# A change to a kernel

A Trainium2 kernel in raw Bass. Each change is traced through the code before it is run; then its result is given, and at the end why.

## The inputs

From the reference program:

~~~python
D_MODEL = 1024
BATCH = 1
SEQ = 512
DEPTH = 1
HEAD_DIM = 64
SB_HEADS = 8
SB_WIDTH = SB_HEADS * HEAD_DIM
RW_HEADS = 8
RW_WIDTH = RW_HEADS * HEAD_DIM
DECAY_LORA = 64
ICLR_LORA = 64
GATE_LORA = 160
N_BRANCHES = 2
SHIFT_WIDTH = 3 * RW_WIDTH + DECAY_LORA + ICLR_LORA + GATE_LORA
IN_COLS = 3 * SB_WIDTH + SHIFT_WIDTH + N_BRANCHES * D_MODEL
N_GROUPS = 4
EXPERTS_PER_GROUP = 8
N_EXPERTS = N_GROUPS * EXPERTS_PER_GROUP
TOP_K_IN_GROUP = 2
D_EXPERT = 512
Q_BLOCK = 128
NORM_EPS = 1e-6
GN_EPS = 64e-5
L2_EPS = 1e-12
kernel_name = 'hybrid_stickbreak_rwkv7_hmoe_block'
_drawn_inputs = setup_inputs
def setup_inputs(seed: int = 0) -> dict:
    key = jax.random.key(seed)
    ks = jax.random.split(key, 32)
    f32 = jnp.float32
    L = DEPTH
    def nrm(k, shape, scale):
        return jax.random.normal(k, shape, f32) * scale
    return {
        'x': nrm(ks[0], (BATCH, SEQ, D_MODEL), 1.0),
        'c': nrm(ks[1], (BATCH, D_MODEL), 1.0),
        'w_mod': nrm(ks[2], (L, D_MODEL, 6 * D_MODEL), 0.5 * D_MODEL ** -0.5),
        'b_mod': nrm(ks[3], (L, 6 * D_MODEL), 0.01),
        'norm_gains': 1.0 + nrm(ks[4], (L, 4, D_MODEL), 0.02),
        'w_in': nrm(ks[5], (L, D_MODEL, IN_COLS), D_MODEL ** -0.5),
        'gate_bias': nrm(ks[6], (L, N_BRANCHES * D_MODEL), 0.01),
        'shift_mu': jax.random.uniform(ks[7], (L, SHIFT_WIDTH), f32),
        'w0': nrm(ks[8], (L, RW_WIDTH), 0.5),
        'w_decay_up': nrm(ks[9], (L, DECAY_LORA, RW_WIDTH), 0.5 * DECAY_LORA ** -0.5),
        'a0': nrm(ks[10], (L, RW_WIDTH), 0.1),
        'w_iclr_up': nrm(ks[11], (L, ICLR_LORA, RW_WIDTH), ICLR_LORA ** -0.5),
        'w_gate_up': nrm(ks[12], (L, GATE_LORA, RW_WIDTH), GATE_LORA ** -0.5),
        'k_k': 0.85 + nrm(ks[13], (L, RW_WIDTH), 0.05),
        'k_a': 1.0 + nrm(ks[14], (L, RW_WIDTH), 0.05),
        'r_k': nrm(ks[15], (L, RW_HEADS, HEAD_DIM), 0.1),
        'lnx_w': 1.0 + nrm(ks[16], (L, RW_WIDTH), 0.02),
        'lnx_b': nrm(ks[17], (L, RW_WIDTH), 0.01),
        'w_o_sb': nrm(ks[18], (L, SB_WIDTH, D_MODEL), SB_WIDTH ** -0.5),
        'w_o_rw': nrm(ks[19], (L, RW_WIDTH, D_MODEL), RW_WIDTH ** -0.5),
        'w_out': nrm(ks[20], (L, D_MODEL, D_MODEL), D_MODEL ** -0.5),
        'w_group': nrm(ks[21], (L, D_MODEL, N_GROUPS), D_MODEL ** -0.5),
        'w_router': nrm(ks[22], (L, D_MODEL, N_EXPERTS), D_MODEL ** -0.5),
        'w_up1': nrm(ks[23], (L, N_EXPERTS, D_MODEL, D_EXPERT), D_MODEL ** -0.5),
        'w_up3': nrm(ks[24], (L, N_EXPERTS, D_MODEL, D_EXPERT), D_MODEL ** -0.5),
        'w_down': nrm(ks[25], (L, N_EXPERTS, D_EXPERT, D_MODEL), D_EXPERT ** -0.5),
    }
def setup_inputs(seed=0):
    import zlib
    import numpy as np
    out = dict(_drawn_inputs(seed))
    spreads = {}
    factors = {'gate_bias': 7.372, 'k_k': 4.407, 'lnx_w': 3.122, 'lnx_b': 8.0}
    for name, (base, spread) in spreads.items():
        noise = np.random.default_rng([zlib.crc32(name.encode()), seed]).standard_normal(out[name].shape)
        drawn = base * np.exp(spread * noise) if base else spread * noise
        out[name] = __import__('jax').numpy.asarray(drawn.astype(out[name].dtype))
    for name, factor in factors.items():
        out[name] = (out[name] * factor).astype(out[name].dtype)
    return out
~~~

## The kernel

This version passes the check below. Parts that the changes do not touch are left out, as marked.

~~~python
from contextlib import ExitStack
import numpy as np
import concourse.bass as bass
from concourse import mybir
F32 = mybir.dt.float32
F32R = mybir.dt.float32r
I32 = mybir.dt.int32
ALU = mybir.AluOpType
ACT = mybir.ActivationFunctionType
AX = mybir.AxisListType.X
P = 128
T = 512
D = 1024
KD = D // P
NT = T // P
W = 512
FT = W // P
HD = 64
# ... lines 19 to 21 left out
E = 32
EG = 8
NG = 4
CAP = 64
NSET = 3
LOOPED = 30
MAXO = 18
MAXB = LOOPED + MAXO + (E - LOOPED)
# ... lines 30 to 61 left out
def constants():
# ... lines 63 to 85 left out
    put("blk18", np.broadcast_to(LOOPED + np.arange(MAXO)[None, :], (P, MAXO)))
    put("dest", np.concatenate([p + P * np.arange(4)[None, :] + T * ch - NOWHERE for ch in range(2)], 1))
    put("half", p // 64)
    put("eps", np.broadcast_to(np.array([[1e-6, 64e-5, 1.0, 0.0]]), (P, 4)))
    return m
def build(nc, x, c, w_mod, b_mod, gains, w_in, gate_bias, shift_mu, w0, w_decay_up, a0, w_iclr_up, w_gate_up,
# ... lines 92 to 94 left out
    with ctx:
# ... lines 96 to 99 left out
        h2_dram = nc.dram_tensor("h2_rows", [T, D], F32, kind="Internal").ap()
        mod_dram = nc.dram_tensor("late_rows", [4, D], F32, kind="Internal").ap()
        ye_dram = nc.dram_tensor("choice_rows", [2 * T * 2, D // 2], F32, kind="Internal").ap()
        cst = sb("cst", [P, NCONST])
        par = sb("par", [P, NPAR])
        wr = sb("wr", [P, KD, NG + E])
        with (nc.sbuf_tensor("w_parts", [P, 2, 2, KD, P], F32R) as w_parts,
              nc.sbuf_tensor("between0", [P, 2 * 4096 + 3 * 2048], F32), nc.sbuf_tensor("h_upper", [P, KD, T], F32R) as h_hi,
              nc.sbuf_tensor("between1", [P, 2048], F32), nc.sbuf_tensor("h_lower", [P, KD, T], F32R) as h_lo):
# ... lines 109 to 113 left out
        hT = arena[:, 15:17, :].rearrange("p a (k t) -> p (a k) t", t=T)
        tri_r = sb("tri_r", [P, 2, P], F32R)
        prow = sb("prow", [NROW, P])
        raw = sb("raw", [P, 2, T + 1])
        PC = sb("PC", [P, FT * NCH])
        ST = sb("ST", [P, 2, FT * HD])
        SDZ = sb("SDZ", [P, 2, FT * HD])
        SD, Zs = SDZ[:, 0, :], SDZ[:, 1, :]
        SAs = sb("SAs", [P, 2, FT * HD])
        rt = sb("rt", [P, 2048 // 4])
        routf = sb("routf", [P, 16])
        idx_i = sb("idx_i", [CAP, MAXB], I32)
        dst_i = sb("dst_i", [P, MAXB], I32)
        idx_now = sb("idx_now", [CAP, NSET], I32)
        dst_now = sb("dst_now", [P, NSET], I32)
        nblk_i = sb("nblk_i", [1, 24], I32)
        ps = ctx.enter_context(nc.psum_tensor("ps", [P, 8, 512], F32))
# ... lines 131 to 134 left out
        def V(name, i=None, n=1):
            a, w = PAR[name]
            return par[:, a:a + w] if i is None else par[:, a + i:a + i + n]
# ... lines 138 to 141 left out
        eps_rms, eps_gn, one = K("eps")[:, 0:1], K("eps")[:, 1:2], K("eps")[:, 2:3]
# ... lines 143 to 168 left out
        silp = rt[:, 0:32 * KD].rearrange("p (k m) -> p k m", k=KD)
        acc_l = [raw[:, 0, 0:512], raw[:, 1, 0:512]] + [a[:, :, :].rearrange("p b n -> p (b n)") for a in (ST, SAs, SDZ)]
        acc_l += [rt[:, :], S(12, 1)[:, 1024:1536], S(12, 1)[:, 1536:2048]]
# ... lines 172 to 174 left out
        shift_wr = rt[:, 0:KD * (NG + E)].rearrange("p (k n) -> p k n", k=KD)
        shift_row = rt[:, 470:470 + NG + E]
        h2tok = S(5, 1).rearrange("p (b n) -> p b n", b=2)
        osb = raw[:, :, 1:T + 1]
        gates_rw = ring[:, 2, :].rearrange("p (k t) -> p k t", k=KD)
        gated = S(5, 1)[:, 0:1024].rearrange("p (b n) -> p b n", b=2)
        eset_up = [(ring[:, 0, :], ring[:, 1, :]), (S(8, 2), S(10, 2)), (S(0, 2), S(15, 2))]
        eset_down = [(ring[:, 2, 0:2048], ring[:, 2, 2048:4096]), (S(6, 1), S(7, 1)), (S(2, 1), S(5, 1))]
        hrow = [S(14, 1)[0:CAP, 0:D], S(14, 1)[0:CAP, D:2 * D], S(13, 1)[0:CAP, D:2 * D]]
# ... lines 184 to 191 stand in the diff
            q, o = k // 4, 512 * (k % 4)
            first, step = ((8, 2), (0, 15))[u - 1]
            return arena[:, first + q:first + q + step + 1:step, o:o + 512]
        row_out = raw[:, :, :].rearrange("p a n -> p (a n)")[:, 0:D]
        rsc = S(12, 1)
        selb = S(13, 1)[:, 0:2 * NT * MAXB].rearrange("p (c t b) -> p c t b", c=2, t=NT)
        ovb = S(13, 1)[:, 400:400 + MAXO * E].rearrange("p (m e) -> p m e", e=E)
        def rview(a, n, t):
# ... lines 200 to 206 stand in the diff
        prow_zero, rows_in, rows_turned = sem("prow_zero"), sem("rows_in"), sem("rows_turned")
        consts_in, params_in, lora_in, x_in = sem("consts_in"), sem("params_in"), sem("lora_in"), sem("x_in")
        ring_in = [sem(f"place{i}_in") for i in range(7)]
        dve_chunk = sem("dve_chunk")
        act_link, dve_link = sem("act_link"), sem("dve_link")
        acc_ready, modcol_done, modcol_ready = sem("acc_ready"), sem("modcol_done"), sem("modcol_ready")
        rstd0, xn_ready, xT_done, xT_even, xT_odd = sem("rstd0"), sem("xn_ready"), sem("xT_done"), sem("xT_even"), sem("xT_odd")
# ... lines 214 to 239 left out
        register_pass = sem("register_pass")
# ... lines 241 to 244 left out
        logit_done, gsum_ready, oh_ready, rank_done, sel_ready, idx_done, route_ready = (sem(n) for n in (
            "logit_done", "gsum_ready", "oh_ready", "rank_done", "sel_ready", "idx_done", "route_ready"))
# ... lines 247 to 249 left out
        hg_done, hg_ready, up_done, sil_ready, hid_ready, ht_done, ht_ready, down_done, yo_ready = (sem(n) for n in (
            "hg_done", "hg_ready", "up_done", "sil_ready", "hid_ready", "ht_done", "ht_ready", "down_done", "yo_ready"))
        hrow_in, yo_stored = [sem(f"hrow_in{u}") for u in range(NSET)], [sem(f"yo_stored{u}") for u in range(NSET)]
        UP_BANK, DOWN_BANK = (2, 3, 6), (4, 5, 7)
        selT_ready, none_stored = sem("selT_ready"), sem("none_stored")
        fin_first, fin_ss, fin_sum, fin_row, fin_rstd, first_ready, fin_ready = (sem(n) for n in (
            "fin_first", "fin_ss", "fin_sum", "fin_row", "fin_rstd", "first_ready", "fin_ready"))
        FIN_BANK = (6, 2, 0, 4)
# ... lines 258 to 284 left out
        before = {}
# ... lines 286 to 312 left out
        def load_expert(eng, u, m, e):
# ... lines 314 to 321 left out
            else:
                src = dn[:, bass.ds(e, 1), :, :].rearrange("p a k n -> p (a k) n")
# ... lines 324 to 334 left out
        def _(sp):
# ... lines 336 to 375 left out
            first = lambda i, m: esrc[i][:, bass.ds(2, 1), 2048 * m:2048 * m + 2048].rearrange("p a n -> p (a n)")
            first_down = dn[:, bass.ds(2, 1), :, :].rearrange("p a k n -> p (a k) n")
            sp.wait_ge(x1_ready, 2 * NT)
            for m in range(2):
                sp.dma_start(eset_up[2][0][:, 2048 * m:2048 * m + 2048], first(0, m)).then_inc(w_in_sem[2][m], 16)
# ... lines 381 to 384 left out
            for m in range(2):
                sp.dma_start(eset_up[2][1][:, 2048 * m:2048 * m + 2048], first(1, m)).then_inc(w_in_sem[2][m], 16)
            sp.dma_start(eset_down[2][1], first_down[:, 1, :]).then_inc(w_in_sem[2][2], 16)
            with sp.Fori(0, LOOPED // NSET - 1) as it:
                for u in range(NSET):
# ... lines 390 to 393 left out
                    sp.wait_ge(down_done, NSET * it + (u + 1))
# ... lines 395 to 397 left out
            with sp.If(n_over > 0):
                with sp.Fori(0, n_over) as it:
                    for u in range(NSET):
                        e = sp.value_load(nblk_i[0:1, bass.ds(NSET * it + 2 + u, 1)], min_val=0, max_val=E - 1)
                        sp.wait_ge(up_half, NSET * it + (LOOPED + u + 1 - NSET))
                        load_expert(sp, u, 0, e)
                        sp.wait_ge(up_done, NSET * it + (LOOPED + u + 1 - NSET))
                        load_expert(sp, u, 1, e)
                        sp.wait_ge(down_done, NSET * it + (LOOPED + u + 1 - NSET))
# ... lines 407 to 410 left out
            again = sp.value_load(nblk_i[0:1, 20:21], min_val=LOOPED // NSET - 1, max_val=(LOOPED + MAXO) // NSET - 1)
            for u in range(E - LOOPED):
                sp.wait_ge(up_half, NSET * again + (u + 1))
                sp.sem_inc(register_pass, 1)
                load_expert(sp, u, 0, LOOPED + u)
                sp.wait_ge(up_done, NSET * again + (u + 1))
                sp.sem_inc(register_pass, 1)
                load_expert(sp, u, 1, LOOPED + u)
# ... lines 419 to 427 stand in the diff
                    row = 2 * (T * ch + P * t)
                    sp.dma_start(fin[t][:, ch, :], ye_dram[row:row + 2 * P, :].rearrange("(p h) n -> p (h n)", h=2)).then_inc(ring_in[t], 16)
            for t in range(NT):
                sp.wait_ge(*((first_ready, t + 1) if t < NT - 1 else (fin_ready, 1)))
                sp.dma_start(out[0, P * t:P * t + P, :], fin[t][:, 1, :]).then_inc(out_stored, 16)
            sp.wait_ge(out_stored, 16 * NT)
        @block.gpsimd
        def _(pool):
# ... lines 436 to 468 left out
            nc.gpsimd.memset(none, 0.0).then_inc(hrow_zero, 1)
# ... lines 470 to 472 left out
            def gather_rows(u, index):
                nc.gpsimd.indirect_dma_start(
                    out=hrow[u], out_offset=None, in_=h2_dram, in_offset=bass.IndirectOffsetOnAxis(ap=index, axis=0),
                    bounds_check=T - 1, oob_is_err=False).then_inc(hrow_in[u], 16)
            def scatter_rows(u, index):
                nc.gpsimd.indirect_dma_start(
                    out=ye_dram, out_offset=bass.IndirectOffsetOnAxis(ap=index, axis=0), in_=yo[:, u, :], in_offset=None,
                    bounds_check=4 * T - 1, oob_is_err=False).then_inc(yo_stored[u], 16)
            for u in range(NSET):
                gather_rows(u, idx_i[:, u:u + 1])
            pool.wait_ge(route_ready, 1)
# ... lines 484 to 492 stand in the diff
                    nc.gpsimd.tensor_copy(idx_now[:, u:u + 1], idx_i[:, bass.ds(NSET * it + (NSET + u), 1)]).then_inc(idx_link, 1)
                    pool.wait_ge(idx_link, NSET * it + (u + 1))
                    pool.sem_inc(register_pass, 1)
                    gather_rows(u, idx_now[:, u:u + 1])
                    pool.wait_ge(yo_ready, NSET * it + (u + 1))
                    nc.gpsimd.tensor_copy(dst_now[:, u:u + 1], dst_i[:, bass.ds(NSET * it + u, 1)]).then_inc(dst_link, 1)
                    pool.wait_ge(dst_link, NSET * it + (u + 1))
                    pool.sem_inc(register_pass, 1)
                    scatter_rows(u, dst_now[:, u:u + 1])
            for u in range(E - LOOPED):
                pool.wait_ge(hg_done, NSET * again + (u + 1))
                pool.sem_inc(register_pass, 1)
                gather_rows(u, idx_i[:, LOOPED + MAXO + u:LOOPED + MAXO + u + 1])
            for u in range(NSET):
                pool.wait_ge(yo_ready, NSET * again + (u + 1))
                nc.gpsimd.tensor_copy(dst_now[:, u:u + 1], dst_i[:, bass.ds(NSET * again + u, 1)]).then_inc(dst_link, 1)
# ... lines 509 to 517 stand in the diff
        @block.scalar
        def _(act):
            links = [0]
            def link(ins):
                links[0] += 1
                ins.then_inc(act_link, 1)
                act.wait_ge(act_link, links[0])
# ... lines 525 to 549 left out
            for t in range(NT):
                link(A(xn[:, t, :], xin[:, t, :], ACT.Square, accum_out=V("ss", t)))
            link(A(V("ss", 0, 4), V("ss", 0, 4), ACT.Ln, scale=1.0 / D, bias=eps_rms))
            A(V("rs", 8, 4), V("ss", 0, 4), ACT.Exp, scale=-0.5).then_inc(rstd0, 1)
            act.wait_ge(mod_done, 1)
            def weight_upper(n):
# ... lines 556 to 559 left out
                A(w_parts[:, n % 2, 0, :, 0:w], chunk(name, KD)[:, :, a:a + w], ACT.Copy).then_inc(w_rounded, 1)
# ... lines 561 to 563 left out
            for k in range(KD):
# ... lines 565 to 570 left out
                A(h_hi[:, k, :], hT[:, k, :], ACT.Copy).then_inc(h_rounded, 1)
            g = 0
            def evac(dst, func, **kw):
                nonlocal g
                act.wait_ge(pa_done, g + 1)
                bank = ps[:, g % 6, 0:T]
# ... lines 577 to 580 left out
            for n in range(15):
                if n >= 2:
                    act.wait_ge(shifted, n - 1)
                evac(raw[0:32 if n == 2 else P, n % 2, 1:T + 1], ACT.Copy)
# ... lines 585 to 595 left out
            for f in range(FT):
                evac(S4(s_g)[:, f, :], ACT.Copy)
# ... lines 598 to 604 left out
            for f in range(FT):
                evac(S4(s_q)[:, f, :], ACT.Copy, scale=HD ** -0.5)
            for f in range(FT):
                evac(S4(s_ka)[:, f, :], ACT.Copy)
            act.wait_ge(tok_src, 1)
            for t in range(NT):
                evac(S4(s_va)[:, t, :], ACT.Copy)
            for n in range(0, 3 * NCH, 2):
# ... lines 613 to 616 left out
                A(dst[64:128, cc, :, :], src[:, :, 64:128], ACT.Copy).then_inc(tr_act, 1)
            act.wait_ge(lora_in, 16 * 5)
            A(tri_r[:, 0, :], K("ntri"), ACT.Copy)
            A(tri_r[:, 1, :], K("nones"), ACT.Copy).then_inc(lora_tri, 1)
# ... lines 621 to 629 left out
            def round_term(h):
                act.wait_ge(sp_masked, h + 1)
                A(sp_hi[h % 2], e_buf[h % 2], ACT.Copy).then_inc(sp_rounded, 1)
# ... lines 633 to 638 left out
            def values_out(p):
                act.wait_ge(av_all, 2 * p + 2)
                A(S4(s_q)[:, p, :], ps[:, 6, :], ACT.Copy).then_inc(ysb_ready, 1)
# ... lines 642 to 657 left out
            def w_out_of_psum(n):
# ... lines 659 to 663 left out
                A(by_parity(chk[s_W][:, n % FT]), ps[:, 0:2, 0:256].rearrange("p h (c t) -> p h c t", t=C),
                  ACT.Copy).then_inc(invw_evac, 1)
            def swap_halves(f):
                act.wait_ge(gram_evac, 3 * f + 1)
                turned = lambda i, a: by_parity(chk[i][a:a + HD, f])[:, 1 - f % 2]
                A(turned(s_XT, HD), turned(s_W, 0), ACT.Copy)
                A(turned(s_XT, 0), turned(s_W, HD), ACT.Copy).then_inc(invt_swap, 1)
            def output_evac(n):
# ... lines 672 to 674 left out
                A(osb[:, n % 2, :], ps[:, 2 + n % 2, :], ACT.Copy).then_inc(osb_evac, 1)
# ... lines 676 to 687 left out
            for b in range(4):
                act.wait_ge(hp_done, 2 * (b // 2) + 2)
                for f0 in range(2):
                    first = 4 * (b // 2) + (b + f0) % 2
                    A(tok[s_H][:, first:first + 3:2, f0::2, :],
                      ps[:, HP_BANK[b], :].rearrange("p (c f d) -> p c f d", c=2, f=FT)[:, :, f0::2, :],
                      ACT.Copy).then_inc(hp_evac, 1)
            act.wait_ge(modc_turned, 1)
            A(shift_row, ps[:, 3, P:P + NG + E], ACT.Copy)
            link(A(prow[0:32, :], ps[0:32, 3, 0:P], ACT.Copy))
# ... lines 698 to 701 left out
            for cc in range(NCH):
# ... lines 703 to 705 left out
                A(SAs[:, cc % 2, :].rearrange("p (g b v) -> p g b v", b=2, v=HD),
                  ps[:, 4:6, 256:384].rearrange("p b (g v) -> p g b v", v=HD), ACT.Copy).then_inc(sa_evac, 1)
                act.wait_ge(yc_done, cc + 1)
                for a in (0, HD):
                    A(S4(s_y)[a:a + HD, :, C * cc:C * cc + C],
                      ps[HD - a:2 * HD - a, 7 if cc % 2 else 0, 0:256].rearrange("p (f t) -> p f t", f=FT),
                      ACT.Copy).then_inc(yc_evac, 1)
# ... lines 713 to 717 left out
            for f in range(FT):
                act.wait_ge(yrw_mean, f + 1)
                A(S4(s_y2)[:, f, :], S4(s_y)[:, f, :], ACT.Square).then_inc(gn_sq, 1)
# ... lines 721 to 727 left out
            for t in range(NT):
                act.wait_ge(y_done, t + 1)
                link(A(squares[:, 0:512], ps[:, t, :], ACT.Square, accum_out=V("ss", t)))
                A(V("ss", t), V("ss", t), ACT.Identity, scale=1.0 / D, bias=eps_rms).then_inc(half_squared, 1)
            for t in range(NT):
                act.wait_ge(y_done, NT + t + 1)
                A(squares[:, 0:512], ps[:, 4 + t, :], ACT.Square, accum_out=V("ss", 4 + t)).then_inc(half_squared, 1)
                act.wait_ge(half_squared, NT + t + 1)
                link(A(V("ss", 4 + t), V("ss", 4 + t), ACT.Ln, scale=1.0 / D, bias=V("ss", t)))
                A(V("rs", 4 + t), V("ss", 4 + t), ACT.Exp, scale=-0.5).then_inc(rstd1, 1)
                act.wait_ge(x1_ready, 2 * t + 2)
                if t == NT - 1:
                    act.wait_ge(x1T_done, NT + 1)
                    A(hT[:, 0:4, P * t:P * t + P], ps[:, 2, :].rearrange("p (k t) -> p k t", k=4), ACT.Copy).then_inc(x1T_evac, 1)
                link(A(squares, x1[:, t, :], ACT.Square, accum_out=V("ss", 8 + t)))
                link(A(V("ss", 8 + t), V("ss", 8 + t), ACT.Ln, scale=1.0 / D, bias=eps_rms))
                A(V("rs", 8 + t), V("ss", 8 + t), ACT.Exp, scale=-0.5).then_inc(rstd2, 1)
                if t < NT - 1:
                    act.wait_ge(x1T_done, t + 1)
                    A(hT[:, :, P * t:P * t + P], psf[:, 1024 * (t % 2):1024 * (t % 2) + D].rearrange("p (k t) -> p k t", k=KD),
                      ACT.Copy).then_inc(x1T_evac, 1)
                act.wait_ge(rstd2, t + 1)
                if t >= 2:
                    act.wait_ge(h2_stored, 16 * t)
                link(A(h2tok[:, t % 2, :], x1[:, t, :], ACT.Copy, scale=V("rs", 8 + t)))
                act.dma_start(h2_dram[P * t:P * t + P, :], h2tok[:, t % 2, :]).then_inc(h2_stored, 16)
            act.wait_ge(oh_ready, 2)
            A(rt[:, 16:32], rt[:, 0:16], ACT.Exp)
# ... lines 756 to 763 stand in the diff
                A(sil, ps[:, UP_BANK[u], 0:256], ACT.Silu).then_inc(sil_ready, 1)
            def rows_out(u, blocks, stored):
                act.wait_ge(down_done, blocks)
                if stored is not None:
                    act.wait_ge(yo_stored[u], stored)
                A(yo[:, u, :], ps[:, DOWN_BANK[u], :], ACT.Copy).then_inc(yo_ready, 1)
            for u in range(NSET):
                silu_out(u, u + 1)
                rows_out(u, u + 1, None)
            with act.Fori(0, again) as it:
                for u in range(NSET):
# ... lines 775 to 797 stand in the diff
            links = [0]
            def link(ins):
                links[0] += 1
                ins.then_inc(dve_link, 1)
                dve.wait_ge(dve_link, links[0])
            TT, TS, STT, CP = (nc.vector.tensor_tensor, nc.vector.tensor_scalar, nc.vector.scalar_tensor_tensor,
# ... lines 804 to 811 left out
            def mod_rows_out(j):
                dve.wait_ge(mod_done, j + 1)
                CP(acc_e[:, j // 2, 512 * (j % 2):512 * (j % 2) + 512], ps[:, 5 + j % 2, :]).then_inc(acc_ready, 1)
            def modulation(acc, src_of, arrive, free, ready):
                arrive()
                for k in range(KD):
# ... lines 818 to 820 left out
                    else:
                        ins = STT(acc, w, V("silc", k), acc, ALU.mult, ALU.add)
# ... lines 823 to 833 left out
            for t in range(NT):
                TS(xn[:, t, :], xin[:, t, :], V("rs", 8 + t), None, ALU.mult).then_inc(xn_ready, 1)
# ... lines 836 to 838 left out
            CP(par[:, 0:NROW], ps[:, 7, P:P + NROW]).then_inc(par_ready, 1)
# ... lines 840 to 844 left out
            STT(V("A1"), V("A1"), 1.0, V("g0"), ALU.add, ALU.mult).then_inc(modcol_ready, 1)
# ... lines 846 to 859 left out
            for n, (m, dst, r_) in enumerate(order):
# ... lines 861 to 864 left out
                link(TT(dst, b[:, 0:T], b[:, 1:T + 1], ALU.subtract))
                STT(dst, dst, V("mu", m)[0:r_, :], b[:, 1:T + 1], ALU.mult, ALU.add).then_inc(shifted, 1)
# ... lines 867 to 890 left out
            link(STT(ARv[:, :, 0, :], P3(s_kk), -1.0, P3(s_sig), ALU.mult, ALU.mult))
# ... lines 892 to 913 left out
            for n in range(1, 3 * NCH, 2):
# ... lines 915 to 918 left out
                CP(dst[64:128, cc, :, :], src[:, :, 64:128]).then_inc(tr_dve, 1)
            dve.wait_ge(tr_done, 3 * NCH)
            for p in range(NH // 2):
                if p >= 1:
                    dve.wait_ge(av_all, 2 * p)
                for i in range(2):
                    dve.wait_ge(log_ready, 2 * p + i + 1)
                    STT(e_buf[i], z_of[i], 0.0, l_buf[i], ALU.max, ALU.add).then_inc(sp_ready, 1)
# ... lines 927 to 933 left out
            for j in range(NH):
                dve.wait_ge(lcol_done, j + 1)
                TT(own[:, j % 4], ps[:, LATE_BANK[j], :].rearrange("p (q n) -> p q n", q=4),
                   K("ident").rearrange("p (o n) -> p o n", o=1).broadcast_to((P, 4, P)), ALU.mult).then_inc(lcol_evac, 1)
# ... lines 938 to 986 left out
            for cc in range(NCH):
                if cc == 0:
                    dve.wait_ge(hp_evac, 8)
                    CP(Zs[:, :], tok[s_H][:, 0, :, :].rearrange("p f v -> p (f v)")).then_inc(zc_evac, 1)
# ... lines 991 to 995 left out
                if cc < NCH - 1:
                    if cc == 0:
                        dve.wait_ge(st_done, 1)
                        CP(ST[:, 1, :], ps[:, 6, 0:256]).then_inc(st_evac, 1)
# ... lines 1000 to 1006 left out
            for f in range(FT):
                dve.wait_ge(gn_sum, f + 1)
                STT(S4(s_y)[:, f, :], ps[:, GN_BANK[f], :], -1.0 / HD, S4(s_y)[:, f, :], ALU.mult, ALU.add).then_inc(yrw_mean, 1)
# ... lines 1010 to 1032 left out
            o1 = lambda a: a.rearrange("p (t o) -> p t o", o=1)
            R = rview
# ... lines 1035 to 1040 left out
            def choose(t0):
                t1 = t0 + 2
                of = lambda a: a[:, t0:t1]
                def first_max(vals, n, mx, oh_, tmp, idx):
# ... lines 1045 to 1047 left out
                    link(TT(of(oh_), io[:, :, 0:n].broadcast_to((P, 2, n)), bc(of(idx), n), ALU.is_equal))
                link(nc.vector.tensor_reduce(of(gmax), of(gl), AX, ALU.max))
                TT(of(rt[:, 0:16].rearrange("p (t n) -> p t n", t=NT)), of(gl), bc(of(gmax), NG), ALU.subtract)
                first_max(gl, NG, gmax, ohg, tmg, i_g)
                og = of(ohg).rearrange("p t (g o) -> p t g o", o=1).broadcast_to((P, 2, NG, EG))
# ... lines 1053 to 1057 left out
                first_max(ml, E, m1, oh1, tme, i1)
                link(STT(of(ml), of(oh1), -2 * BIG, of(ml), ALU.mult, ALU.add))
                link(nc.vector.tensor_reduce(of(m2), of(ml), AX, ALU.max))
                first_max(ml, E, m2, oh2, tme, i2)
                link(TT(of(o1(rt[:, 32:36])), of(m2), of(m1), ALU.subtract))
                TT(of(oh), of(oh1), of(oh2), ALU.add).then_inc(oh_ready, 1)
            for t in range(NT):
# ... lines 1065 to 1073 left out
                STT(x1[:, t, 512:1024], y_late[:, t, :], V("rs", 4 + t), x1[:, t, 512:1024], ALU.mult, ALU.add).then_inc(x1_ready, 1)
                STT(x1[:, t, 0:512], y, V("rs", 4 + t), x1[:, t, 0:512], ALU.mult, ALU.add).then_inc(x1_ready, 1)
            dve.wait_ge(x1T_done, NT)
            CP(hT[:, 4:KD, P * (NT - 1):P * NT], ps[:, 3, :].rearrange("p (k t) -> p k t", k=4)).then_inc(x1T_evac, 1)
# ... lines 1078 to 1081 left out
            turn = rt[:, 248:248 + 2 * NT]
            place = rt[:, 200 + 2 * NT * 5:200 + 2 * NT * 6]
            i12 = rt[:, 56:64]
            STT(turn.rearrange("p (c t) -> p c t", c=2), i_g.rearrange("p t o -> p o t").broadcast_to((P, 2, NT)), -float(EG),
                i12.rearrange("p (c t) -> p c t", c=2), ALU.mult, ALU.add)
            link(TS(place, i12, float(LOOPED), float(MAXO), ALU.is_ge, ALU.mult))
            link(TT(place, place, i12, ALU.add))
            dve.wait_ge(rank_done, 1)
            rk_all, cnt = ps[:, 4, 0:NT * E], ps[:, 4, NT * E:NT * E + E]
            nov, ends, base = rt[:, 104:136], rt[:, 136:168], rt[:, 168:200]
            cmp7 = R(944, 7 * E, 7)
            link(TT(cmp7, cnt.rearrange("p (o e) -> p o e", o=1).broadcast_to((P, 7, E)),
                    K("m64")[:, 1:8].rearrange("p (m o) -> p m o", o=1).broadcast_to((P, 7, E)), ALU.is_gt))
            link(nc.vector.tensor_reduce(nov.rearrange("p (e o) -> p e o", o=1), cmp7.rearrange("p m e -> p e m"), AX, ALU.add))
            link(nc.vector.tensor_tensor_scan(ends, K("ones")[:, 0:E], nov, float(LOOPED), ALU.mult, ALU.add))
            link(TT(base, ends, nov, ALU.subtract))
            N2 = 2 * NT
            oh12, tm12 = R(432, 256, N2), R(1680, 256, N2)
            rk_, bs_, q_, blk_, rr = (rt[:, 200 + N2 * a:200 + N2 * a + N2] for a in range(5))
            by_choice = lambda a: a.rearrange("p (c t) e -> p c (t e)", c=2)
            link(TT(by_choice(tm12), rk_all.rearrange("p (o n) -> p o n", o=1).broadcast_to((P, 2, NT * E)),
                    by_choice(oh12), ALU.mult))
            link(nc.vector.tensor_reduce(o1(rk_), tm12, AX, ALU.add))
            link(TT(tm12, oh12, base.rearrange("p (o e) -> p o e", o=1).broadcast_to((P, N2, E)), ALU.mult))
            link(nc.vector.tensor_reduce(o1(bs_), tm12, AX, ALU.add))
            c7 = R(944, 7 * N2, N2)
            link(TT(c7, o1(rk_).broadcast_to((P, N2, 7)),
                    K("m64")[:, 1:8].rearrange("p (o m) -> p o m", o=1).broadcast_to((P, N2, 7)), ALU.is_ge))
            link(nc.vector.tensor_reduce(o1(q_), c7, AX, ALU.add))
            link(STT(blk_, bs_, -1.0, q_, ALU.add, ALU.add))
            link(TT(blk_, blk_, place, ALU.subtract))
            link(STT(blk_, q_, 0.0, blk_, ALU.is_gt, ALU.mult))
            TT(blk_, blk_, place, ALU.add)
            link(STT(rk_, turn, 2.0, rk_, ALU.mult, ALU.add))
            link(STT(rr, q_, -float(CAP), rk_, ALU.mult, ALU.add))
            link(TS(turn, rr, float(CAP), -float(CAP), ALU.is_ge, ALU.mult))
            link(TT(rr, rr, turn, ALU.add))
            TT(R(1168, 512, N2), io[:, :, 0:CAP].broadcast_to((P, N2, CAP)), o1(rr).broadcast_to((P, N2, CAP)), ALU.is_equal)
            ohb = selb.rearrange("p c t b -> p (c t) b")
            for i in range(N2):
                TS(ohb[:, i, :], K("iota64")[:, 0:MAXB], blk_[:, i:i + 1], K("dest")[:, i:i + 1], ALU.is_equal, ALU.mult).then_inc(sel_ready, 1)
            dve.wait_ge(idx_done, 1)
            second, where = rt[:, 300:300 + MAXB], rt[:, 360:360 + MAXB]
            link(TS(where, ps[:, 3, 0:MAXB], float(NOWHERE), None, ALU.add))
            link(TS(second, where, float(T), -float(T), ALU.is_ge, ALU.mult))
            TT(idx_i[:, :], where[0:CAP], second[0:CAP], ALU.add).then_inc(idx_ready, 1)
            ov = ovb
            b18 = K("blk18")[0:1, :].rearrange("p (m o) -> p m o", o=1).broadcast_to((1, MAXO, E))
            link(TT(ov[0:1], ends[0:1].rearrange("p (o e) -> p o e", o=1).broadcast_to((1, MAXO, E)), b18, ALU.is_le))
            over_e = rt[0:1, 260:260 + MAXO]
            link(nc.vector.tensor_reduce(over_e.rearrange("p (m o) -> p m o", o=1), ov[0:1], AX, ALU.add))
            link(TS(over_e, over_e, float(E - 1), None, ALU.min))
            link(CP(nblk_i[0:1, 2:2 + MAXO], over_e))
            lt6 = rt[0:1, 280:280 + MAXO // NSET]
            link(TT(lt6, K("blk18")[0:1, 0:MAXO:NSET], ends[0:1, E - 1:E].broadcast_to((1, MAXO // NSET)), ALU.is_lt))
            link(nc.vector.tensor_reduce(rt[0:1, 288:289], lt6, AX, ALU.add))
            link(CP(nblk_i[0:1, 1:2], rt[0:1, 288:289]))
            link(TS(nblk_i[0:1, 0:1], rt[0:1, 288:289], float(LOOPED // NSET), None, ALU.add))
            TS(nblk_i[0:1, 20:21], rt[0:1, 288:289], float(LOOPED // NSET - 1), None, ALU.add).then_inc(route_ready, 1)
            TS(dst_i[:, :], where, 2.0, K("half"), ALU.mult, ALU.add).then_inc(dst_ready, 1)
            dve.wait_ge(gsum_ready, 1)
            gs = o1(rt[:, 64:68])
            link(nc.vector.tensor_reduce(gs, rt[:, 16:32].rearrange("p (t n) -> p t n", t=NT), AX, ALU.add))
# ... lines 1145 to 1154 stand in the diff
                dve.wait_ge(hg_done, count)
                for k in range(KD):
                    last = TS(hgT[:, k, :], ps[:, 0, CAP * k:CAP * k + CAP], V("A1", k), V("SH1", k), ALU.mult, ALU.add)
                last.then_inc(hg_ready, 1)
            def expert_dve(u, it):
                dve.wait_ge(sil_ready, NSET * it + (u + 1))
                TT(hid, sil, ps[:, UP_BANK[u], 256:512], ALU.mult).then_inc(hid_ready, 1)
# ... lines 1162 to 1167 stand in the diff
                    rows_turned_in(NSET * it + (u + 2))
            expert_dve(0, steps)
            rows_turned_in(NSET * steps + 2)
            expert_dve(1, steps)
            row2 = row_out.rearrange("p (h n) -> p h n", h=2)
            def two(a):
                return a.rearrange("p (h n) -> p h n", h=2)
# ... lines 1175 to 1188 stand in the diff
            TT(fin[3][:, 1, :], fin[3][:, 1, :], x1[:, 3, :], ALU.add).then_inc(fin_ready, 1)
        @block.tensor
        def _(pe):
            mm, tr = nc.tensor.matmul, nc.tensor.transpose
            ident = K("ident")
            pe.wait_ge(consts_in, 16)
            def mod_rows(j):
# ... lines 1196 to 1203 left out
            def mod_columns(j):
# ... lines 1205 to 1207 left out
                for k in range(KD):
                    last = mm(ps[h:h + 64, 7, 8 * (j // 2) + k:8 * (j // 2) + k + 1], a[:, k, :], K("ones")[:, 0:1], start=True,
                              stop=True, skip_group_check=True)
                return last
            def x_transpose_tile(k):
                for t in range(NT):
                    src = xn[:, t, :].rearrange("p (q k) -> p k q", k=KD)[:, k, :]
                    last = tr(ps[:, k % 7, P * t:P * t + P], src, ident)
# ... lines 1216 to 1218 left out
            tr(ps[:, 7, P:P + NROW], prow[:, :], ident[0:NROW, 0:NROW]).then_inc(rows_turned, 1)
# ... lines 1220 to 1332 left out
            def values(p):
                pe.wait_ge(gs_evac, 2 * p + 2)
                pe.wait_ge(att_masked, 2 * p + 2)
                for j in range(NT):
                    for a in (0, HD):
                        h = 2 * p + a // HD
                        last = mm(ps[a:a + HD, 6, P * j:T], S4(s_va)[:, j, HD * h:HD * h + HD],
                                  e_buf[h % 2][:, OFF[j]:OFF[j] + WID[j]], start=(j == 0), stop=(j == NT - 1),
                                  skip_group_check=True)
# ... lines 1342 to 1388 left out
            for f in range(FT):
                def products(src, o):
                    for cc in range(NCH):
                        for a in (0, HD):
                            last = mm(psf[a:a + HD, o + P * cc:o + P * cc + P], chk[src][a:a + HD, f, cc, :],
                                      AR[a:a + HD, f, cc, :, :].rearrange("p a t -> p (a t)"), start=True, stop=True,
                                      skip_group_check=True)
# ... lines 1396 to 1466 left out
            for k in range(KD):
                last = mm(ps[:, 3, P:P + NG + E], K("ones"), shift_wr[:, k, :], start=(k == 0), stop=(k == KD - 1),
                          skip_group_check=True)
# ... lines 1470 to 1549 left out
            def transposes_x1(t):
                if t:
                    pe.wait_ge(x1T_evac, t)
                for half in (1, 0):
                    pe.wait_ge(x1_ready, 2 * t + 2 - half)
                    for k in range(4 * half, 4 * half + 4):
                        last = tr(psf[:, 1024 * (t % 2) + P * k:1024 * (t % 2) + P * k + P], x1[:, t, P * k:P * k + P], ident)
                    if t == NT - 1 or half == 0:
                        last.then_inc(x1T_done, 1)
            def router_logits(t):
                pe.wait_ge(x1T_evac, t + 1 if t < NT - 1 else NT + 1)
                for k in range(KD):
                    last = mm(ps[:, 4 + t, 0:NG + E], hT[:, k, P * t:P * t + P], wr[:, k, :], start=(k == 0),
                              stop=(k == KD - 1), skip_group_check=True)
# ... lines 1564 to 1581 left out
            def idle_products(count):
                for _ in range(count):
                    mm(ps[:, 1, :], K("ones"), cst[:, 0:512], start=True, stop=True, skip_group_check=True)
# ... lines 1585 to 1590 left out
            def ranks(t0):
                pe.wait_ge(oh_ready, t0 // 2 + 1)
                mm(ps[:, 4, E * t0:E * (t0 + 2)], K("before"), oh[:, t0:t0 + 2, :], start=(t0 == 0), stop=False, skip_group_check=True)
                for q in (t0, t0 + 1):
                    last = mm(ps[:, 4, E * (q + 1):E * (NT + 1)].rearrange("p (t e) -> p t e", e=E), K("ones"),
                              oh[:, q:q + 1, :].broadcast_to((P, NT - q, E)), start=False, stop=(q == NT - 1), skip_group_check=True)
# ... lines 1597 to 1600 left out
            for ch in range(2):
                ohr = rview(1168 + 256 * ch, 256, 4)
                for t in range(NT):
                    pe.wait_ge(sel_ready, NT * ch + t + 1)
                    for hf in range(2):
                        last = mm(ps[64 * hf:64 * hf + 64, 3, 0:MAXB], ohr[:, t, :], selb[:, ch, t, :], start=(ch == 0 and t == 0),
                                  stop=(ch == 1 and t == NT - 1))
            last.then_inc(idx_done, 1)
            idle_products(2)
            def turn_rows(u, count):
                pe.wait_ge(hrow_in[u], count * 16)
                pe.sem_inc(register_pass, 1)
                hv = hrow[u].rearrange("p (q k) -> p k q", k=KD)
                for k in range(KD):
                    last = tr(ps[:, 0, CAP * k:CAP * k + CAP], hv[:, k, :], ident[0:CAP, 0:CAP])
                last.then_inc(hg_done, 1)
            def expert_up(u, it):
                pe.wait_ge(hg_ready, NSET * it + (u + 1))
                pe.wait_ge(w_in_sem[u][0], it * 32 + 32)
                for k in range(KD):
# ... lines 1621 to 1623 left out
                    for hf in range(2):
                        last = mm(ps[64 * hf:64 * hf + 64, UP_BANK[u], :].rearrange("p (m n) -> p m n", m=2), hgT[:, k, :],
                                  up_pair(u, k)[:, :, 256 * hf:256 * hf + 256], start=(k == 0), stop=(k == KD - 1))
                last.then_inc(up_done, 1)
            def expert_down(u, it):
                pe.wait_ge(hid_ready, NSET * it + (u + 1))
                for j in range(2):
                    last = tr(ps[:, 1, P * j:P * j + P], hid.rearrange("p (n j) -> p j n", j=2)[:, j, :], ident)
# ... lines 1632 to 1634 left out
                hv2 = hidT.rearrange("p (j h s) -> p j h s", j=2, h=2)
                for k in range(4):
                    wd = eset_down[u][k // 2].rearrange("p (k n) -> p k n", k=2)
                    for hf in range(2):
                        last = mm(ps[64 * hf:64 * hf + 64, DOWN_BANK[u], :], hv2[:, k % 2, k // 2, :],
                                  wd[:, k % 2, 512 * hf:512 * hf + 512], start=(k == 0), stop=(k == 3))
                last.then_inc(down_done, 1)
# ... lines 1642 to 1683 stand in the diff
def kernel(**inputs):
    import concourse.bacc as bacc
    from concourse.bass_utils import run_bass_kernel_spmd
    nc = bacc.Bacc("TRN2", target_bir_lowering=False, num_devices=1)
    arrays, args = {}, []
    for name in _INS:
        a = np.ascontiguousarray(inputs[name])
# ... lines 1691 to 1694 left out
    args.append(nc.dram_tensor("out_0", (1, T, D), F32, kind="ExternalOutput").ap())
# ... lines 1696 to 1698 left out
~~~

## The check

Each version is built for the chip and then run in the instruction-level simulator with its race detector on. The run must end, and the outputs must be finite and agree with the reference within bounds. A version can fail by a data race, a semaphore race, a deadlock, NaN or inf, wrong values, a read of memory that it has not written, or a refusal by the build. The simulator fills memory that was never written with NaN and refuses most reads of bytes that still belong to an earlier tile. The race detector takes semaphore waits and drains, with what follows from them, as order. Queue order serves between TensorE's matmuls and transposes, except in the row-tile case below; on another engine it does not order a compute instruction's write after an earlier compute instruction's read, whatever the distance. It also counts as data races, when nothing orders them, two engines on one PSUM bank and 32-partition quadrant, reads included; two matmuls from different row tiles of one tiling mode into one bank and quadrant; and two Pool instructions in which different Q7 cores both read or both write the same 16 partitions, the cores being counted from each operand's start partition. A wait on an engine's compute instruction covers its earlier compute instructions. Most reads of SBUF or PSUM bytes last written under another tensor's name are refused, padding included.

## Change 1, to the kernel above

~~~diff
--- before.py
+++ after.py
@@ -184,8 +184,11 @@
         hgT = S(12, 1)[:, 0:512].rearrange("p (k s) -> p k s", k=KD)
         yo = S(12, 1)[:, 512:2048].rearrange("p (b n) -> p b n", b=NSET)
         sil, hid, hidT = (S(13, 1)[:, 256 * i:256 * i + 256] for i in range(3))
+        ADDED_BY_DVE, SUMS_AT = (1, 3), {1: 4, 3: 6}
         def whole(t):
             return ps[:, FIN_BANK[t]:FIN_BANK[t] + 2, :]
+        def total(t):
+            return fin[t][:, 0, :].rearrange("p (h n) -> p h n", h=2) if t in ADDED_BY_DVE else whole(t)
         def up_pair(u, k):
             if u == 0:
                 return ring[:, 0:2, 512 * k:512 * k + 512]
@@ -200,7 +203,9 @@
             return rsc[:, a:a + n].rearrange("p (t n) -> p t n", t=t)
         fin = [S(i).rearrange("p (a n) -> p a n", a=2) for i in (0, 1, 15, 16)]
         fin_sq = S(2).rearrange("p (a n) -> p a n", a=2)
-        selw = SDZ[:, 0, :].rearrange("p (t s) -> p t s", t=NT)
+        selw = SDZ[:, :, :].rearrange("p e (t s) -> p e t s", t=NT)
+        last_rows = yo[:, 0:2, :]
+        scaled = SAs[:, :, :].rearrange("p b (t s) -> p (b t) s", t=NT)
         selT = SAs[:, :, :].rearrange("p b n -> p (b n)")
         none = ST[:, :, :].rearrange("p b n -> p (b n)")
         silp_ready, mod_done, wr_in = sem("silp_ready"), sem("mod_done"), sem("wr_in")
@@ -419,9 +424,9 @@
                 sp.wait_ge(down_done, NSET * again + (u + 1))
                 sp.sem_inc(register_pass, 1)
                 load_expert(sp, u, 2, LOOPED + u)
-            sp.wait_ge(none_stored, 16)
+            sp.wait_ge(none_stored, 16 * (E - LOOPED))
             for u in range(NSET):
-                sp.wait_ge(yo_stored[u], again * 16 + (32 if u == 0 else 16))
+                sp.wait_ge(yo_stored[u], again * 16 + 16)
                 sp.sem_inc(register_pass, 1)
             for t in range(NT):
                 for ch in range(2):
@@ -484,9 +489,10 @@
             again = pool.value_load(nblk_i[0:1, 20:21], min_val=LOOPED // NSET - 1, max_val=(LOOPED + MAXO) // NSET - 1)
             pool.wait_ge(dst_ready, 1)
             pool.wait_ge(hrow_zero, 2)
-            nc.gpsimd.indirect_dma_start(
-                out=ye_dram, out_offset=bass.IndirectOffsetOnAxis(ap=dst_i[:, MAXB - 1:MAXB], axis=0), in_=none, in_offset=None,
-                bounds_check=4 * T - 1, oob_is_err=False).then_inc(none_stored, 16)
+            for b in range(MAXB - (E - LOOPED), MAXB):
+                nc.gpsimd.indirect_dma_start(
+                    out=ye_dram, out_offset=bass.IndirectOffsetOnAxis(ap=dst_i[:, b:b + 1], axis=0), in_=none, in_offset=None,
+                    bounds_check=4 * T - 1, oob_is_err=False).then_inc(none_stored, 16)
             with pool.Fori(0, again) as it:
                 for u in range(NSET):
                     pool.wait_ge(hg_done, NSET * it + (u + 1))
@@ -509,9 +515,6 @@
                 pool.wait_ge(dst_link, NSET * again + (u + 1))
                 pool.sem_inc(register_pass, 1)
                 scatter_rows(u, dst_now[:, u:u + 1])
-            pool.wait_ge(yo_ready, NSET * again + (NSET + 1))
-            pool.sem_inc(register_pass, 1)
-            scatter_rows(0, dst_i[:, MAXB - 2:MAXB - 1])
             for t in range(NT - 1):
                 pool.wait_ge(fin_row, t + 1)
                 nc.gpsimd.tensor_tensor(fin[t][:, 1, :], fin[t][:, 1, :], x1[:, t, :], ALU.add).then_inc(first_ready, 1)
@@ -756,8 +759,6 @@
             A(rt[:, 36:40], rt[:, 32:36], ACT.Exp).then_inc(gsum_ready, 1)
             act.wait_ge(route_ready, 1)
             nc.scalar.preload_act_table_set("silu_and_others")
-            act.wait_ge(idx_done, 2)
-            A(selT, ps[:, 7, :], ACT.Copy).then_inc(selT_ready, 1)
             again = act.value_load(nblk_i[0:1, 20:21], min_val=LOOPED // NSET - 1, max_val=(LOOPED + MAXO) // NSET - 1)
             def silu_out(u, blocks):
                 act.wait_ge(up_done, blocks)
@@ -775,23 +776,31 @@
                     silu_out(u, NSET * it + (NSET + u + 1))
                     rows_out(u, NSET * it + (NSET + u + 1), it * 16 + 16)
             silu_out(0, NSET * again + (NSET + 1))
-            rows_out(0, NSET * again + (NSET + 1), again * 16 + 16)
+            act.wait_ge(idx_done, 2)
+            A(selT, ps[:, 6, :], ACT.Copy).then_inc(selT_ready, 1)
+            act.wait_ge(down_done, NSET * again + (NSET + 1))
+            for u in range(2):
+                act.wait_ge(yo_stored[u], again * 16 + 16)
+            act.sem_inc(register_pass, 1)
+            for hf in range(2):
+                A(last_rows[0:64, hf, :], ps[64 * hf:64 * hf + 64, DOWN_BANK[0], :], ACT.Copy).then_inc(yo_ready, 1)
             silu_out(1, NSET * again + (NSET + 2))
             nc.scalar.preload_act_table_set("natural_log_exp_and_others")
             def weigh_first(t):
                 act.wait_ge(ring_in[t], 16 * slot_of.count(t) + 32)
                 A(fin[t][:, 0, :], fin[t][:, 0, :], ACT.Copy, scale=routf[:, t:t + 1]).then_inc(fin_first, 1)
             def square_sum(t):
-                link(A(fin_sq[:, t % 2, :].rearrange("p (h n) -> p h n", h=2), whole(t), ACT.Square, accum_out=V("ss", 12 + t)))
+                link(A(fin_sq[:, t % 2, :].rearrange("p (h n) -> p h n", h=2), total(t), ACT.Square, accum_out=V("ss", 12 + t)))
                 link(A(V("ss", 12 + t), V("ss", 12 + t), ACT.Ln, scale=1.0 / D, bias=eps_rms))
                 A(V("rs", 12 + t), V("ss", 12 + t), ACT.Exp, scale=-0.5).then_inc(fin_rstd, 1)
             weigh_first(0)
-            rows_out(1, NSET * again + (NSET + 2), again * 16 + 16)
             weigh_first(1)
+            act.wait_ge(down_done, NSET * again + (NSET + 2))
+            A(last_rows[64:128, 0, :], ps[0:64, DOWN_BANK[1], :], ACT.Copy).then_inc(yo_ready, 1)
+            weigh_first(2)
+            weigh_first(3)
             for t in range(NT):
-                if t + 2 < NT:
-                    weigh_first(t + 2)
-                act.wait_ge(fin_sum, t + 1)
+                act.wait_ge(*((fin_ss, SUMS_AT[t]) if t in ADDED_BY_DVE else (fin_sum, t + 1)))
                 square_sum(t)
         @block.vector
         def _(dve):
@@ -1145,10 +1154,8 @@
             link(STT(rt[:, 68:72], rt[:, 36:40], 1.0, rt[:, 64:68], ALU.add, ALU.mult))
             link(nc.vector.reciprocal(routf[:, 0:4], rt[:, 68:72]))
             link(TT(routf[:, 4:8], routf[:, 0:4], rt[:, 36:40], ALU.mult))
-            wlast, ohl = rt[:, 420:420 + N2], R(1168, 512, N2)
-            link(STT(wlast, blk_, float(MAXB - 1), routf[:, 0:N2], ALU.is_equal, ALU.mult))
-            link(TT(ohl, ohl, o1(wlast).broadcast_to((P, N2, CAP)), ALU.mult))
-            TT(selw, ohl[:, 0:NT, :], ohl[:, NT:N2, :], ALU.add).then_inc(sel_ready, 1)
+            ohl = R(1168, 512, N2)
+            wlast = [rt[:, 420 + N2 * i:420 + N2 * i + N2] for i in range(2)]
             dve.wait_ge(route_ready, 1)
             steps = dve.value_load(nblk_i[0:1, 0:1], min_val=LOOPED // NSET, max_val=(LOOPED + MAXO) // NSET)
             def rows_turned_in(count):
@@ -1162,6 +1169,11 @@
                 dve.wait_ge(ht_done, NSET * it + (u + 1))
                 CP(hidT, ps[:, 1, 0:256]).then_inc(ht_ready, 1)
             rows_turned_in(1)
+            for i in range(2):
+                link(STT(wlast[i], blk_, float(MAXB - 2 + i), routf[:, 0:N2], ALU.is_equal, ALU.mult))
+                link(TT(scaled, ohl, o1(wlast[i]).broadcast_to((P, N2, CAP)), ALU.mult))
+                TT(selw[:, i, :, :], scaled[:, 0:NT, :], scaled[:, NT:N2, :], ALU.add).then_inc(sel_ready, 1)
+                dve.wait_ge(sel_ready, 2 * NT + 1 + i)
             with dve.Fori(0, steps) as it:
                 for u in range(NSET):
                     expert_dve(u, it)
@@ -1175,14 +1187,22 @@
             def combine(t):
                 dve.wait_ge(fin_first, t + 1)
                 STT(fin[t][:, 0, :], fin[t][:, 1, :], routf[:, 4 + t:5 + t], fin[t][:, 0, :], ALU.mult, ALU.add).then_inc(fin_ss, 1)
+            def add_last(t):
+                dve.wait_ge(fin_sum, t + 1)
+                TT(two(fin[t][:, 0, :]), two(fin[t][:, 0, :]), whole(t), ALU.add).then_inc(fin_ss, 1)
             def scaled_row(t):
                 dve.wait_ge(fin_rstd, t + 1)
-                return STT(two(fin[t][:, 1, :]), whole(t), V("rs", 12 + t), row2, ALU.mult, ALU.mult)
+                return STT(two(fin[t][:, 1, :]), total(t), V("rs", 12 + t), row2, ALU.mult, ALU.mult)
             combine(0)
             combine(1)
+            dve.wait_ge(down_done, NSET * steps + 2)
+            dve.sem_inc(register_pass, 1)
+            CP(last_rows[64:128, 1, :], ps[64:128, DOWN_BANK[1], :]).then_inc(yo_ready, 1)
             combine(2)
+            add_last(1)
+            combine(3)
             scaled_row(0).then_inc(fin_row, 1)
-            combine(3)
+            add_last(3)
             scaled_row(1).then_inc(fin_row, 1)
             scaled_row(2).then_inc(fin_row, 1)
             link(scaled_row(3))
@@ -1642,42 +1662,41 @@
             turn_rows(0, 1)
             pe.wait_ge(route_ready, 1)
             steps = pe.value_load(nblk_i[0:1, 0:1], min_val=LOOPED // NSET, max_val=(LOOPED + MAXO) // NSET)
-            pe.wait_ge(sel_ready, 2 * NT + 1)
-            for hf in range(2):
-                for t in range(NT):
-                    last = mm(ps[64 * hf:64 * hf + 64, 7, P * t:P * t + P], selw[:, t, :], ident, start=True, stop=True,
-                              skip_group_check=True)
-            last.then_inc(idx_done, 1)
             with pe.Fori(0, steps) as it:
                 for u in range(NSET):
                     expert_up(u, it)
                     turn_rows((u + 1) % NSET, it + (1 if u + 1 < NSET else 2))
                     expert_down(u, it)
+            pe.wait_ge(sel_ready, 2 * NT + 2)
+            for t in range(NT):
+                last = mm(ps[:, 6, P * t:P * t + P], selw[:, :, t, :], ident, start=True, stop=True, skip_group_check=True)
+            last.then_inc(idx_done, 1)
             expert_up(0, steps)
             turn_rows(1, steps + 1)
             expert_down(0, steps)
             expert_up(1, steps)
             expert_down(1, steps)
             def add_first_choices(t):
-                pe.wait_ge(fin_ss, t + 1)
+                pe.wait_ge(fin_ss, {0: 1, 2: 3}[t])
                 for hf in range(2):
                     mm(ps[:, FIN_BANK[t] + hf, :], ident, fin[t][:, 0, 512 * hf:512 * hf + 512], start=True, stop=False,
                        skip_group_check=True)
-            def add_last_expert(t):
+            def add_last_experts(t, first):
                 for hf in range(2):
-                    last = mm(ps[:, FIN_BANK[t] + hf, :], selT[64 * hf:64 * hf + 64, P * t:P * t + P],
-                              yo[64 * hf:64 * hf + 64, 1, :], start=False, stop=True, skip_group_check=True)
+                    last = mm(ps[:, FIN_BANK[t] + hf, :], selT[:, P * t:P * t + P], last_rows[:, hf, :], start=first, stop=True,
+                              skip_group_check=True)
                 last.then_inc(fin_sum, 1)
             pe.wait_ge(selT_ready, 1)
-            pe.wait_ge(yo_ready, NSET * steps + 1)
+            pe.wait_ge(yo_ready, NSET * steps + 2)
             pe.sem_inc(register_pass, 1)
             add_first_choices(0)
-            pe.wait_ge(yo_ready, NSET * steps + 2)
+            pe.wait_ge(yo_ready, NSET * steps + 4)
             pe.sem_inc(register_pass, 1)
-            add_last_expert(0)
-            for t in range(1, NT):
-                add_first_choices(t)
-                add_last_expert(t)
+            add_last_experts(0, False)
+            add_last_experts(1, True)
+            add_first_choices(2)
+            add_last_experts(2, False)
+            add_last_experts(3, True)
 _INS = ['x', 'c', 'w_mod', 'b_mod', 'norm_gains', 'w_in', 'gate_bias', 'shift_mu', 'w0', 'w_decay_up', 'a0',
         'w_iclr_up', 'w_gate_up', 'k_k', 'k_a', 'r_k', 'lnx_w', 'lnx_b', 'w_o_sb', 'w_o_rw', 'w_out',
         'w_group', 'w_router', 'w_up1', 'w_up3', 'w_down']
~~~

### Trace

1. The diff, in order.
   - New names: `ADDED_BY_DVE`, `SUMS_AT` and `total(t)`, which is `fin[t][:, 0, :]` for t = 1, 3 and PSUM otherwise.
   - `selw` becomes [P,2,4,64] over SDZ. `last_rows` is `yo[:, 0:2, :]`. `scaled` lies over SAs.
   - SP: `none_stored` target 32, `yo_stored[0]` target lowered by 16.
   - Pool: two zero scatters (blocks 48, 49). The scatter of block 48's rows is gone.
   - ACT: the `selT` copy moves later and reads bank 6. Block 48's rows go to `last_rows[0:64]`, half of block 49's to `last_rows[64:128, 0]`. The tail waits change.
   - DVE: selection weights are built after `rows_turned_in(1)`, one set per block. DVE copies the other half of block 49. `add_last(1)` and `add_last(3)` are new.
   - PE: selection transpose into bank 6 after the loop, and a new final sum.

2. Counts. Let N = 3*steps = 3*again + 3, with N = 30 and again = 9 at the minimum, N = 48 and again = 15 at the maximum. Each `yo_stored[u]` gets again + 1 scatters, so 16*again + 16 is its full count. `none_stored` gets 2*16 = 32 and SP asks for 32. Does removing the third scatter leave a wait short? SP now asks the same value for all three sets; this closes.

3. Selection build. `sel_ready` reaches 8 from the one-hot loop, then 9 and 10; PE waits 2*4+2 = 10. Could pass i=1 overwrite `scaled` while pass 0 still reads it? `dve.wait_ge(sel_ready, 2 * NT + 1 + i)` waits for 9 first. `ohl` is S(12)[1168:1680] and overlaps `yo[:, 1]` (1024:1536) and `yo[:, 2]`. ACT writes these after `down_done`, which needs `hid_ready` from the DVE instruction after these builds. This closes.

4. Bank 6. It is `UP_BANK[2]`. After the loop, PE has passed `expert_down(2, ...)`, whose `hid_ready` wait follows both the Silu and the DVE product reading bank 6. The stationary `selw[:, :, t, :]` is 2 x 64 = 128 columns, so output partition 64*e + s is slot s of block 48+e. ACT reads it after `idx_done` 2, and PE reuses bank 6 only after `selT_ready`. `selT` in SAs overwrites `scaled`, whose reads precede `sel_ready` 10. This closes.

5. `last_rows`. Down output partition 64*hf + s holds column half hf. ACT copies halves 0 and 1 of block 48 to partitions 0:64; block 49's halves go to 64:128. The matmul with `last_rows[:, hf, :]` contracts over both blocks, matching `selT`. The ACT overwrite follows `yo_stored[0]` and `yo_stored[1]` at full count. DVE writes `last_rows[64:128, 1, :]` with no `yo_stored` wait; is it ordered after the scatter? `combine(0)` waited on `fin_first`, raised by ACT after its own `yo_stored` waits, so yes. ACT reads partitions 0:64 of bank 5 and DVE reads 64:128, which are different quadrants; the Trainium skill's PSUM page says such accesses may coincide.

6. `yo_ready` has two incrementing engines. ACT gives N+1 and N+2 before `fin_first`; DVE's increment follows `fin_first` 2. PE's N+2 wait is therefore met by ACT alone, and N+4 needs all four. This closes.

7. Order of the tail, looking for a cycle. `fin_ss`: combine(0) 1, combine(1) 2, combine(2) 3, add_last(1) 4, combine(3) 5, add_last(3) 6. PE waits 1 and 3; ACT waits 4 and 6. `fin_sum` 1 and 2 come after `yo_ready` N+4, and 3 and 4 after `fin_ss` 3. ACT finishes all four `weigh_first` before `square_sum(0)`. DVE reaches `fin_sum` 2 with only `combine(2)` in front. No cycle appears.

8. PSUM in the tail. PE writes 6,7, then 2,3, then 0,1, then 4,5. Banks 2 and 3 are free by `hid_ready`, 0 by `hg_ready`, 4 and 5 by `yo_ready` N+4. Bank 1 depends on left-out lines around `ht_ready`. For t = 1, 3 the single matmul per bank has start=True, so nothing stale is added.

9. `add_last(t)` reads and writes `fin[t][:, 0, :]` in place, and `combine(t)` also reads and writes it, on the same engine. Which wait separates them?
   For t=1: `dve.wait_ge(fin_sum, 2)`. PE raised that after `yo_ready` N+4, which includes DVE's `CP(last_rows[64:128, 1, :], ...)`, issued after `combine(1)`. A wait on a compute instruction covers its engine's earlier compute instructions, so this is ordered.

10. For t=3 the DVE stream is `combine(3)`, `scaled_row(0)`, `add_last(3)`. `combine(3)` raises `fin_ss` to 5. `scaled_row(0)` waits `fin_rstd` 1, which comes from ACT after `fin_sum` 1 and precedes any ACT `fin_ss` wait. `add_last(3)` waits `fin_sum` 4. PE raises it from `add_last_experts(3, True)`, whose latest DVE-related wait is `pe.wait_ge(fin_ss, {0: 1, 2: 3}[t])` at 3, meaning `combine(2)`. Does anything wait for `fin_ss` 5 before `add_last(3)`? ACT's waits are 4 (leading to `fin_rstd` 2) and 6 (itself raised by `add_last(3)`); DVE has no `link` there. Nothing does.

11. Consequence: `combine(3)` reads `fin[3][:, 0, :]`, and `add_last(3)` writes the same bytes with no semaphore path between. The check states that queue order outside TensorE does not order a compute instruction's write after an earlier compute instruction's read at any distance, so `scaled_row(0)` in between does not help for this pair. The Trainium skill's VectorE page reports that one intervening DVE op removed staleness on hardware, so values would probably be right, but the detector counts waits. The pair is on every run, independent of routing.

12. Remaining places. `scaled_row(1)` waits `fin_rstd` 2, which follows `fin_ss` 4 and so covers `add_last(1)`. `scaled_row(3)` waits `fin_rstd` 4, following `fin_ss` 6. `add_last` has one PSUM input and one SBUF input, which is legal.

13. Weighing: layout, counts, banks and progress close. The t=3 in-place sum lacks the ordering that t=1 obtains through `yo_ready`. Forecast: the race detector reports the DVE pair `combine(3)` / `add_last(3)` on `fin[3][:, 0, :]`.

Verdict before the run: it fails with a data race (chance of passing: 10 in 100).

### Result

The version was refused by the build.

~~~text
AssertionError: matmul: the stationary operand (lhsT) lowers to [[512, 128], [256, 2], [1, 64]], which must be a [K, M] pattern with exactly one free dimension (got 3 dims including the partition dim); slice or rearrange lhsT so its free dims merge (the compiler back end: "RHS AP can only have one free dimension")
  line 1715, in kernel: build(nc, *args)
  line 1210, in build: @block.tensor
  line 1672, in _: last = mm(ps[:, 6, P * t:P * t + P], selw[:, :, t, :], ident, start=True, stop=True, skip_group_check=True)
~~~

## Trying a fix

The message refuses the selection matmul's stationary operand. `selw` views SDZ as block, tile, slot, so `selw[:, :, t, :]` has a row step of 512, two blocks 256 apart and 64 adjacent slots. A block step of 256 is not 64, so the free dims cannot merge. The change brought this in by widening `selw` and multiplying both blocks at once. The repair places each tile's 2 x 64 columns together: `selw` becomes tile, block, slot, and its writer and reader follow. The same bytes serve. Hidden behind the refusal is the pair of steps 10 and 11: `add_last(3)` overwrites `fin[3][:, 0, :]` without a wait on `combine(3)`. It needs `fin_ss` 5, that is `SUMS_AT[t] - 1`, inside `add_last`.

~~~diff
--- before.py
+++ after.py
@@ -204,5 +204,5 @@
         fin = [S(i).rearrange("p (a n) -> p a n", a=2) for i in (0, 1, 15, 16)]
         fin_sq = S(2).rearrange("p (a n) -> p a n", a=2)
-        selw = SDZ[:, :, :].rearrange("p e (t s) -> p e t s", t=NT)
+        selw = SDZ[:, :, :].rearrange("p a (b e s) -> p (a b) e s", b=2, e=2)
         last_rows = yo[:, 0:2, :]
         scaled = SAs[:, :, :].rearrange("p b (t s) -> p (b t) s", t=NT)
@@ -1173,5 +1173,5 @@
                 link(STT(wlast[i], blk_, float(MAXB - 2 + i), routf[:, 0:N2], ALU.is_equal, ALU.mult))
                 link(TT(scaled, ohl, o1(wlast[i]).broadcast_to((P, N2, CAP)), ALU.mult))
-                TT(selw[:, i, :, :], scaled[:, 0:NT, :], scaled[:, NT:N2, :], ALU.add).then_inc(sel_ready, 1)
+                TT(selw[:, :, i, :], scaled[:, 0:NT, :], scaled[:, NT:N2, :], ALU.add).then_inc(sel_ready, 1)
                 dve.wait_ge(sel_ready, 2 * NT + 1 + i)
             with dve.Fori(0, steps) as it:
@@ -1189,4 +1189,5 @@
                 STT(fin[t][:, 0, :], fin[t][:, 1, :], routf[:, 4 + t:5 + t], fin[t][:, 0, :], ALU.mult, ALU.add).then_inc(fin_ss, 1)
             def add_last(t):
+                dve.wait_ge(fin_ss, SUMS_AT[t] - 1)
                 dve.wait_ge(fin_sum, t + 1)
                 TT(two(fin[t][:, 0, :]), two(fin[t][:, 0, :]), whole(t), ALU.add).then_inc(fin_ss, 1)
@@ -1670,5 +1671,6 @@
             pe.wait_ge(sel_ready, 2 * NT + 2)
             for t in range(NT):
-                last = mm(ps[:, 6, P * t:P * t + P], selw[:, :, t, :], ident, start=True, stop=True, skip_group_check=True)
+                last = mm(ps[:, 6, P * t:P * t + P], selw[:, t, :, :].rearrange("p e s -> p (e s)"), ident, start=True,
+                          stop=True, skip_group_check=True)
             last.then_inc(idx_done, 1)
             expert_up(0, steps)
~~~

Each stationary slice becomes 128 adjacent words at offset 128*t, with slot s of block 48+e still on output partition 64*e + s. The new waits ask for `fin_ss` 3 and 5, raised by `combine(2)` and `combine(3)`, both issued earlier on the same queue, so no cycle arises. Space and totals stay the same. The remaining risk is another fault behind the build refusal, in the left-out lines or in the semaphore order of the tail. Chance of passing: 80 in 100.

The patched version passed the check.

The build now takes the stationary slice, and the check found nothing further; the patched version was not run on a chip. The layout part cures the refusal. Whether the wait for `fin_ss` 5 was needed no run shows, since the two were tried together. For t = 1 the wait for 3 adds order on `combine(2)` that `add_last(1)` does not need. Nothing of the change is taken back.

## Why change 1 failed

The deciding rule, stated by the message, is that a matmul's stationary operand must keep one free dimension after its dimensions merge. Here the two neighbours, of counts 2 and 64, merge only when the outer step equals the inner step times the inner count. Before the change each call took `selw[:, t, :]`, a single run of 64, so the rule was met whatever the step of t.

The order rule for the in-place sum is the check's: outside TensorE, queue order does not place a compute instruction's write after an earlier compute instruction's read. Before the change no `add_last` existed.

The trace in hindsight. Step 4 went wrong. It took `selw[:, :, t, :]` to be "2 x 64 = 128 columns" and closed on the count, without writing out the steps. The shape and view were printed, so the steps could be computed before the run, and whether the operand was legal was owed a check. Step 13 then repeated that the layout closes.

The verdict was right that the version fails and wrong about how. Steps 9 to 11 predicted a race of `combine(3)` with `add_last(3)`. No program had been built, so that race was never run. The reasoning fits the printed waits, and the patched version lacks this gap: its `add_last` waits for `fin_ss` 5 when t is 3.

To carry over. When a change gives a matmul a stationary operand sliced from a view with more axes, write out its [step, count] pairs and check that the free dimensions merge into one; a total of 128 columns does not show it.
